# Rescheduling the TensorE column sums for the decay cumulants and the q/k L2 norms inside the attention and projection loop

A Trainium2 kernel in raw Bass, reviewed for correctness before it was run.

## The reference

~~~python
import math
import jax, jax.numpy as jnp
from jax import lax
import numpy as np
D_MODEL = 1024
BATCH = 1
SEQ = 512
DEPTH = 1
MIX_WIDTH = D_MODEL
ATTN_WIDTH = D_MODEL // 2
GDN_WIDTH = MIX_WIDTH - ATTN_WIDTH
DIFF_HEAD_DIM = 128
DIFF_QK_DIM = DIFF_HEAD_DIM // 2
DIFF_HEADS = ATTN_WIDTH // DIFF_HEAD_DIM
ATTN_BLOCK = 128
GDN_HEAD_DIM = 128
GDN_HEADS = GDN_WIDTH // GDN_HEAD_DIM
CONV_WIDTH = 4
GDN_CHUNK = 64
IN_COLS = 3 * ATTN_WIDTH + 4 * GDN_WIDTH + 2 * GDN_HEADS
N_KEYS = 128
N_EXPERTS = N_KEYS * N_KEYS
PEER_HEADS = 8
PEER_TOPK = 16
PEER_KEY_DIM = 256
PEER_HALF = PEER_KEY_DIM // 2
PEER_BLOCK = 128
MOD_CHUNKS = 6
NORM_EPS = 1e-6
NEG_INF = -1e30
kernel_name = "hymba_diffattn_gdn_peer_layer"
def rms_norm(x, gain):
    xf = x.astype(jnp.float32)
    y = xf * lax.rsqrt(jnp.mean(xf * xf, axis=-1, keepdims=True) + NORM_EPS)
    return (y * gain.astype(jnp.float32)).astype(x.dtype)
def l2_norm(x):
    xf = x.astype(jnp.float32)
    return (xf * lax.rsqrt(jnp.sum(xf * xf, axis=-1, keepdims=True) + NORM_EPS)).astype(x.dtype)
def causal_depthwise_conv(x, w):
    C = x.shape[-1]
    return lax.conv_general_dilated(
        x, w[:, None, :].astype(x.dtype), window_strides=(1,),
        padding=[(CONV_WIDTH - 1, 0)], dimension_numbers=("NWC", "WIO", "NWC"),
        feature_group_count=C)
def diff_attention(q, k, v, lam):
    S = q.shape[1]
    H = DIFF_HEADS
    scale = DIFF_QK_DIM ** -0.5
    slopes = 2.0 ** (-8.0 * jnp.arange(1, H + 1, dtype=jnp.float32) / H)
    outs = []
    for blk in range(S // ATTN_BLOCK):
        q0 = blk * ATTN_BLOCK
        kv_len = q0 + ATTN_BLOCK
        qb = q[:, q0:kv_len]
        kb = k[:, :kv_len]
        vb = v[:, :kv_len]
        s = jnp.einsum("bqhmd,bkhmd->bhmqk", qb, kb).astype(jnp.float32) * scale
        rel = (q0 + jnp.arange(ATTN_BLOCK))[:, None] - jnp.arange(kv_len)[None, :]
        bias = jnp.where(rel >= 0, -slopes[:, None, None] * rel, NEG_INF)
        p = jax.nn.softmax(s + bias[None, :, None], axis=-1)
        pd = p[:, :, 0] - lam * p[:, :, 1]
        outs.append(jnp.einsum("bhqk,bkhd->bqhd", pd.astype(v.dtype), vb))
    return jnp.concatenate(outs, axis=1)
def gated_delta_rule_chunked(q, k, v, g, beta):
    out_dtype = v.dtype
    q, k, v, g, beta = (t.astype(jnp.float32) for t in (q, k, v, g, beta))
    B, H, S, dk = k.shape
    dv = v.shape[-1]
    C = GDN_CHUNK
    N = S // C
    q = q * (dk ** -0.5)
    def chunks(t):
        return t.reshape(B, H, N, C, *t.shape[3:])
    q, k, v, g, beta = (chunks(t) for t in (q, k, v, g, beta))
    g = jnp.cumsum(g, axis=-1)
    k_beta = k * beta[..., None]
    v_beta = v * beta[..., None]
    incl = jnp.tril(jnp.ones((C, C), dtype=bool))
    strict = jnp.tril(jnp.ones((C, C), dtype=bool), k=-1)
    gdiff = g[..., :, None] - g[..., None, :]
    decay = jnp.where(incl, jnp.exp(jnp.where(incl, gdiff, 0.0)), 0.0)
    L = jnp.where(strict, jnp.einsum("bhnid,bhnjd->bhnij", k_beta, k) * decay, 0.0)
    rhs = jnp.concatenate([v_beta, k_beta * jnp.exp(g)[..., None]], axis=-1)
    sol = lax.linalg.triangular_solve(L, rhs, left_side=True, lower=True, unit_diagonal=True)
    u, w = sol[..., :dv], sol[..., dv:]
    qk = jnp.einsum("bhnid,bhnjd->bhnij", q, k) * decay
    g_last = g[..., -1]
    def step(state, xs):
        q_c, k_c, u_c, w_c, g_c, gl_c, qk_c = xs
        v_new = u_c - jnp.einsum("bhik,bhkv->bhiv", w_c, state)
        o = (jnp.einsum("bhik,bhkv->bhiv", q_c * jnp.exp(g_c)[..., None], state)
             + jnp.einsum("bhij,bhjv->bhiv", qk_c, v_new))
        k_dec = k_c * jnp.exp(gl_c[..., None] - g_c)[..., None]
        state = state * jnp.exp(gl_c)[..., None, None] + jnp.einsum("bhik,bhiv->bhkv", k_dec, v_new)
        return state, o
    xs = tuple(jnp.moveaxis(t, 2, 0) for t in (q, k, u, w, g, g_last, qk))
    state0 = jnp.zeros((B, H, dk, dv), jnp.float32)
    _, o = lax.scan(step, state0, xs)
    o = jnp.moveaxis(o, 0, 2).reshape(B, H, S, dv)
    return o.astype(out_dtype)
def hybrid_mixer(h, w_in, conv_w, a_log, dt_bias, lambda_q1, lambda_k1, lambda_q2, lambda_k2,
                 attn_norm_gain, gdn_norm_gain, w_out, lambda_init):
    B, S, _ = h.shape
    A, G = ATTN_WIDTH, GDN_WIDTH
    proj = h @ w_in
    qa = proj[..., 0:A].reshape(B, S, DIFF_HEADS, 2, DIFF_QK_DIM)
    ka = proj[..., A:2 * A].reshape(B, S, DIFF_HEADS, 2, DIFF_QK_DIM)
    va = proj[..., 2 * A:3 * A].reshape(B, S, DIFF_HEADS, DIFF_HEAD_DIM)
    lam = (jnp.exp(jnp.sum(lambda_q1.astype(jnp.float32) * lambda_k1.astype(jnp.float32)))
           - jnp.exp(jnp.sum(lambda_q2.astype(jnp.float32) * lambda_k2.astype(jnp.float32)))
           + lambda_init)
    oa = diff_attention(qa, ka, va, lam)
    oa = rms_norm(oa, attn_norm_gain) * (1.0 - lambda_init)
    qkv = jax.nn.silu(causal_depthwise_conv(proj[..., 3 * A:3 * A + 3 * G], conv_w))
    qg = l2_norm(qkv[..., 0:G].reshape(B, S, GDN_HEADS, GDN_HEAD_DIM))
    kg = l2_norm(qkv[..., G:2 * G].reshape(B, S, GDN_HEADS, GDN_HEAD_DIM))
    vg = qkv[..., 2 * G:3 * G].reshape(B, S, GDN_HEADS, GDN_HEAD_DIM)
    z = proj[..., 3 * A + 3 * G:3 * A + 4 * G].reshape(B, S, GDN_HEADS, GDN_HEAD_DIM)
    b_lin = proj[..., 3 * A + 4 * G:3 * A + 4 * G + GDN_HEADS].astype(jnp.float32)
    a_lin = proj[..., 3 * A + 4 * G + GDN_HEADS:].astype(jnp.float32)
    beta = jax.nn.sigmoid(b_lin)
    g = -jnp.exp(a_log.astype(jnp.float32)) * jax.nn.softplus(a_lin + dt_bias.astype(jnp.float32))
    og = gated_delta_rule_chunked(
        qg.transpose(0, 2, 1, 3), kg.transpose(0, 2, 1, 3), vg.transpose(0, 2, 1, 3),
        g.transpose(0, 2, 1), beta.transpose(0, 2, 1))
    og = og.transpose(0, 2, 1, 3)
    og = rms_norm(og, gdn_norm_gain) * jax.nn.silu(z)
    y = jnp.concatenate([oa.reshape(B, S, A), og.reshape(B, S, G)], axis=-1)
    return y @ w_out
def peer_ffn(h, w_query, sub_keys, expert_down, expert_up):
    B, S, D = h.shape
    P = PEER_BLOCK
    K = PEER_TOPK
    blocks = h.reshape((B * S) // P, P, D)
    def block_fn(xb):
        q = (xb @ w_query).reshape(P, PEER_HEADS, 2, PEER_HALF)
        s = jnp.einsum("phcd,hcnd->phcn", q, sub_keys)
        s_top, i_top = lax.top_k(s, K)
        cand = s_top[:, :, 0, :, None] + s_top[:, :, 1, None, :]
        cand_idx = i_top[:, :, 0, :, None] * N_KEYS + i_top[:, :, 1, None, :]
        best, pos = lax.top_k(cand.reshape(P, PEER_HEADS, K * K), K)
        idx = jnp.take_along_axis(cand_idx.reshape(P, PEER_HEADS, K * K), pos, axis=-1)
        gates = jax.nn.softmax(best.astype(jnp.float32), axis=-1).astype(xb.dtype)
        idx = idx.reshape(P, PEER_HEADS * K)
        u = expert_down[idx]
        act = jax.nn.gelu(jnp.einsum("pd,ped->pe", xb, u), approximate=False)
        coef = gates.reshape(P, PEER_HEADS * K) * act
        return jnp.einsum("pe,ped->pd", coef, expert_up[idx])
    return lax.map(block_fn, blocks).reshape(B, S, D)
def setup_inputs(seed: int = 0) -> dict:
    key = jax.random.key(seed)
    ks = jax.random.split(key, 24)
    D = D_MODEL
    def nrm(k, shape, scale):
        return jax.random.normal(k, shape, jnp.float32) * scale
    dt = jnp.exp(jax.random.uniform(ks[10], (DEPTH, GDN_HEADS), jnp.float32,
                                    minval=math.log(1e-3), maxval=math.log(1e-1)))
    return {
        "x": nrm(ks[0], (BATCH, SEQ, D), 1.0),
        "c": nrm(ks[1], (BATCH, D), 1.0),
        "w_mod": nrm(ks[2], (DEPTH, D, MOD_CHUNKS * D), 0.5 * D ** -0.5),
        "b_mod": nrm(ks[3], (DEPTH, MOD_CHUNKS * D), 0.01),
        "pre_mix_gain": 1.0 + nrm(ks[4], (DEPTH, D), 0.02),
        "post_mix_gain": 1.0 + nrm(ks[5], (DEPTH, D), 0.02),
        "pre_ffn_gain": 1.0 + nrm(ks[6], (DEPTH, D), 0.02),
        "post_ffn_gain": 1.0 + nrm(ks[7], (DEPTH, D), 0.02),
        "w_in": nrm(ks[8], (DEPTH, D, IN_COLS), D ** -0.5),
        "conv_w": nrm(ks[9], (DEPTH, CONV_WIDTH, 3 * GDN_WIDTH), CONV_WIDTH ** -0.5),
        "a_log": jnp.log(jax.random.uniform(ks[11], (DEPTH, GDN_HEADS), jnp.float32,
                                             minval=1.0, maxval=16.0)),
        "dt_bias": dt + jnp.log(-jnp.expm1(-dt)),
        "lambda_q1": nrm(ks[12], (DEPTH, DIFF_QK_DIM), 0.1),
        "lambda_k1": nrm(ks[13], (DEPTH, DIFF_QK_DIM), 0.1),
        "lambda_q2": nrm(ks[14], (DEPTH, DIFF_QK_DIM), 0.1),
        "lambda_k2": nrm(ks[15], (DEPTH, DIFF_QK_DIM), 0.1),
        "attn_norm_gain": 1.0 + nrm(ks[16], (DEPTH, DIFF_HEAD_DIM), 0.02),
        "gdn_norm_gain": 1.0 + nrm(ks[17], (DEPTH, GDN_HEAD_DIM), 0.02),
        "w_out": nrm(ks[18], (DEPTH, MIX_WIDTH, D), MIX_WIDTH ** -0.5),
        "w_query": nrm(ks[19], (DEPTH, D, PEER_HEADS * PEER_KEY_DIM), D ** -0.5),
        "sub_keys": nrm(ks[20], (DEPTH, PEER_HEADS, 2, N_KEYS, PEER_HALF), PEER_HALF ** -0.5),
        "expert_down": nrm(ks[21], (DEPTH, N_EXPERTS, D), D ** -0.5),
        "expert_up": nrm(ks[22], (DEPTH, N_EXPERTS, D), D ** -0.5),
    }
def reference(x, c, w_mod, b_mod, pre_mix_gain, post_mix_gain, pre_ffn_gain, post_ffn_gain,
              w_in, conv_w, a_log, dt_bias, lambda_q1, lambda_k1, lambda_q2, lambda_k2,
              attn_norm_gain, gdn_norm_gain, w_out, w_query, sub_keys, expert_down, expert_up):
    for layer in range(DEPTH):
        mod = jax.nn.silu(c) @ w_mod[layer] + b_mod[layer]
        shift_m, scale_m, gate_m, shift_f, scale_f, gate_f = (
            m[:, None, :] for m in jnp.split(mod, MOD_CHUNKS, axis=-1))
        lambda_init = 0.8 - 0.6 * math.exp(-0.3 * layer)
        h = rms_norm(x, pre_mix_gain[layer]) * (1.0 + scale_m) + shift_m
        y = hybrid_mixer(h, w_in[layer], conv_w[layer], a_log[layer], dt_bias[layer],
                         lambda_q1[layer], lambda_k1[layer], lambda_q2[layer], lambda_k2[layer],
                         attn_norm_gain[layer], gdn_norm_gain[layer], w_out[layer], lambda_init)
        x = x + gate_m * rms_norm(y, post_mix_gain[layer])
        h = rms_norm(x, pre_ffn_gain[layer]) * (1.0 + scale_f) + shift_f
        y = peer_ffn(h, w_query[layer], sub_keys[layer], expert_down[layer], expert_up[layer])
        x = x + gate_f * rms_norm(y, post_ffn_gain[layer])
    return x
_drawn_inputs = setup_inputs
def setup_inputs(seed=0):
    import zlib
    import numpy as np
    out = dict(_drawn_inputs(seed))
    spreads = {}
    factors = {'post_ffn_gain': 8.0, 'lambda_q2': 4.591, 'gdn_norm_gain': 3.018}
    for name, (base, spread) in spreads.items():
        noise = np.random.default_rng([zlib.crc32(name.encode()), seed]).standard_normal(out[name].shape)
        drawn = base * np.exp(spread * noise) if base else spread * noise
        out[name] = __import__('jax').numpy.asarray(drawn.astype(out[name].dtype))
    for name, factor in factors.items():
        out[name] = (out[name] * factor).astype(out[name].dtype)
    return out
~~~

## The kernel before

This version passed the check below.

Parts that the change does not touch are left out, as marked.

~~~python
import math
from contextlib import ExitStack
import concourse.bass as bass
from concourse import mybir
F32 = mybir.dt.float32
F32R = mybir.dt.float32r
BF16 = mybir.dt.bfloat16
I32 = mybir.dt.int32
U32 = mybir.dt.uint32
ALU = mybir.AluOpType
ACT = mybir.ActivationFunctionType
AX_X = mybir.AxisListType.X
P = 128
D = 1024
SEQ = 512
KD = D // P
NB = SEQ // P
H = 4
HD = 128
QK = 64
CH = 128
NCH = SEQ // CH
CJ = 64
EPS = 1e-6
NEG = -1e30
LOG_FLOOR = -1e4
LOWEST = -3.4e38
LAMBDA_INIT = 0.8 - 0.6 * math.exp(0.0)
PH = 8
TOPK = 16
N_TILES = 128
T_VA, T_Z, T_KQ, T_GDN, T_OUT, T_QUERY = 0, 4, 8, 16, 28, 36
SLOT0 = T_KQ + 2
N_MOD = 48
T_DOWN = 52
T_UP = T_DOWN + N_TILES
T_ALL = T_UP + N_TILES
RAW = 4
SPLIT = 2
AHEAD = RAW + 2
WSLOT = 4
BEST = (3, 25, 57, 89)
NG = NB - 1
TD = NG * P
ROWS = 8
PICKS = PH * TOPK
APICK = 8
MGROUP = 16
DOWN_BANK = (6, 7, 4, 5)
GATE_TILE = 116
GATE_BANK = (4, 0)
ASQ_STEPS = (1, 4, 7, 8)
CELLS = N_TILES * P * TD
SGROUP = 8
FIRST_PACED, LAST_PACED = 7, 124
POOL_DOWN = 9
LAST = 2
EARLY = 32
GDN_ORDER = (4, 5, 6, 7, 0, 1, 2, 3, 8, 9, 10, 11)
WARM = 11
WARM_QUERY = 6
FINISH = (3, 0, 1, 2)
# ... lines 63 to 65 left out
def build(nc, x, c, mod_tiles, mod_bias_col, gain_cols, in_tiles,
          ba_w, conv_col, a_log, dt_bias, lambdas, head_gain_cols, out_tiles, query_tiles, keys_t,
          expert_tiles, out):
    act_dram = nc.dram_tensor("act_scratch", (N_TILES, P, SEQ), F32).ap()
    gate_flat = nc.dram_tensor("gate_scratch", (CELLS + NG * P * PICKS,), F32).ap()
    gate_dram = gate_flat[0:CELLS].rearrange("(n p t) -> n p t", n=N_TILES, p=P)
    x1_dram = nc.dram_tensor("x1_scratch", (NB, P, D), F32).ap()
    with ExitStack() as ctx:
        def sem(name):
            return ctx.enter_context(nc.semaphore(name))
        cursor = [17408]
        def at(name, shape, dt, offset=None):
            size = 2 if dt == BF16 else 4
            for n in shape[1:]:
                size *= n
            offset = cursor[0] if offset is None else offset
            cursor[0] = offset + (size + 31) // 32 * 32
            assert cursor[0] <= 229344, (name, cursor[0])
# ... lines 84 to 95 left out
        raw = at("raw", [P, RAW, D], F32)
        whi = at("whi", [P, SPLIT, D], F32R)
        wlo = at("wlo", [P, SPLIT, D], F32R)
        acts = cursor[0]
        act_hi = at("act_hi", [P, KD, SEQ], F32R)
# ... lines 101 to 105 left out
        modx = at("modx", [P, 4, D], F32, phase)
        l2r = at("l2r", [P, 8, SEQ], F32, phase)
        modr = at("modr", [P, 8, D], F32)
        cursor[0] -= 4 * D * 4
# ... lines 110 to 123 left out
        TT = at("TT", [P, NB, 512], F32)
        PM = at("PM", [P, NB, 512], F32)
# ... lines 126 to 137 left out
        vnew = at("vnew", [P, 512], F32)
        ones = at("ones", [P, P], F32, cursor[0] - 512 * 4)
        mrow = at("mrow", [P, 576], F32, cursor[0] + 3 * P * 4)
        gsm = at("gsm", [P, 288], F32)
# ... lines 142 to 150 left out
        whi_y = at("whi_y", [P, 2, D // 2], F32R, k_at + 4 * SEQ * 4)
        wlo_y = at("wlo_y", [P, 2, D // 2], F32R)
        LT = at("LT", [P, NB, 512], F32, acts)
        LM = at("LM", [P, NB, 512], F32)
        QKT = at("QKT", [P, NB, 512], F32)
        wT = at("wT", [P, NB, 512], F32)
        egT = at("egT", [P, NB, 512], F32, cursor[0] - NB * 512 * 4)
        carried = vbeta[:, 0, :]
        E = vbeta
        v_copy = {10: state, 11: vnew}
        def out_weights(n):
            if n % 4 >= 2:
                return ((whi_x, wlo_x), (whi_y, wlo_y))[n % 4 - 2]
            return (whi[:, n % SPLIT, :].rearrange("p (a n) -> p a n", a=2),
                    wlo[:, n % SPLIT, :].rearrange("p (a n) -> p a n", a=2))
        def o_hi(k):
            return act_hi[:, k, :] if k < 4 else act_lo[:, k - 4, :]
        def o_lo(k):
            return act_hi[:, k + 4, :] if k < 4 else act_lo[:, k, :]
        M_NOT_AFTER, M_NOT_U, M_U, M_FIRST, MT = 0, 1, 2, 3, 4
        def mask4(m):
            return masks[:, m, :].unsqueeze(1).to_broadcast([P, H, P])
        def by_head(ap):
            return ap.rearrange("p (h n) -> p h n", h=H)
        conv_w = mrow[:, 0:48].rearrange("p (n j) -> p n j", n=12)
        hgain = mrow[:, 48:50]
        lam_in = mrow[:, 304:560]
        lam = mrow[:, 560:564]
        eps_t = small[:, 0:1]
        ssq = small[:, 4:8]
        rstd = small[:, 8:12]
        ssq2 = small[:, 32:40]
        asm = small[:, 40:52].rearrange("p (s v) -> p s v", s=2)
        rx = small[:, 56:60]
        G_BETA, G_Y, G_AY, G_SP, G_LNB, G_A, G_DEC, G_BEXP, G_LOG = range(9)
        G_C, G_B = G_Y, G_AY
        QK_STEPS = (6, 7, 8, 9)
        VK_STEPS = (13, 15, 17, 19)
        V_STEPS = (6, 7, 8, 12)
        CONV_STEPS = {10: (3, 4, 5), 11: (9, 10, 11)}
        CROW_STEPS = (1, 4, 5)
        CEXP_STEPS = (2, 3, 5, 6)
        SUMS_AT = 10
        ROW_BANK = (3, 4, 5, 2)
        GRAM_BANK = (6, 0, 3, 4)
        T1_BANK = (5, 2, 3, 4)
        def g16(i):
            return gsm[:, 16 * i:16 * i + 16]
        g_last = gsm[:, 144:160]
        sums = gsm[:, 216:264]
        cum, cum_last, k_sums, q_sums = (gsm[:, 216 + 16 * i:232 + 16 * i] for i in range(4))
        o_ms = gsm[:, 176:208]
        def heads(g0):
            return o_ms.rearrange("p (b g) -> p b g", b=NB)[:, :, g0:g0 + 4]
        alog4 = gsm[:, 208:212]
        dt4 = gsm[:, 212:216]
        bank = [ctx.enter_context(nc.psum_tensor(f"bank{i}", [P, 512], F32)) for i in range(8)]
        cursor[0] = phase
        S = at("S", [P, NB, 2 * PH, P], F32)
        keys = at("keys", [P, 2 * PH, P], F32)
        qTs = at("qTs", [P, 2, SEQ], F32)
        hfl2 = at("hfl2", [P, 4, SEQ], F32)
        modf = at("modf", [P, 8, D], F32, phase + 32 * 1024)
        zeros = at("zeros", [P, NB * SEQ], F32, kq)
        cursor[0] = phase + 64 * 1024
        whi4 = at("whi4", [P, WSLOT, D], F32R)
        wlo4 = at("wlo4", [P, WSLOT, D], F32R)
        late = cursor[0]
        aout = at("aout", [P, 2, SEQ], F32)
        cand = at("cand", [P, PH, 256], F32)
        match = at("match", [P, PH, TOPK, TOPK], BF16)
        topf = at("topf", [P, 2 * PH, TOPK], BF16)
        best = at("best", [P, PH, TOPK], F32)
        pos = at("pos", [P, P], U32)
        posi = at("posi", [P, P], U32)
        posf = at("posf", [P, P], BF16)
        pick = at("pick", [P, 3, P], F32)
        gsum = at("gsum", [P, 2 * PH], F32)
        esp = at("esp", [P, P], F32)
        first_u = at("first_u", [P, P], U32)
        first_f = at("first_f", [P, P], F32)
        cell = at("cell", [P, P], F32)
        spare = at("spare", [P, P], F32)
        idx_cell = at("idx_cell", [P, NG, P], U32)
        merged = at("merged", [P, NG, P], F32)
# ... lines 236 to 295 left out
        s_bac = sem("ba_columns_copied")
        s_sq = sem("qk_squares")
        s_l2 = sem("q_norm_sums")
        s_l2r = sem("qk_norm_logs")
        s_ce = sem("q_decays_exp")
# ... lines 301 to 304 left out
        s_sc = sem("attn_scores")
        s_mx = sem("attn_max")
        s_ex = sem("attn_exp")
        s_pd = sem("attn_diff")
# ... lines 309 to 385 left out
        def mod_slot(m):
            if m < 16:
                t = modr[:, m % 8, :]
            elif m < 40:
                t = modx[:, m % 4, :] if m % 8 < 4 else modr[:, m % 4, :]
            else:
# ... lines 392 to 397 left out
        def _(sp):
# ... lines 399 to 453 left out
            def down_tiles(t0, count):
                with sp.Fori(0, count // 4) as i:
                    for j in range(4):
# ... lines 457 to 459 left out
                        sp.wait_ge(s_lo, t + (T_DOWN + AHEAD - RAW + 1))
                        slot = (T_DOWN + AHEAD + j) % RAW
                        dq(raw[:, slot, :], expert_tiles[t + AHEAD]).then_inc(s_raw[slot], 16)
            def gates_in(t, j):
                dq(a_in[:, j, :], act_dram[t, :, 0:TD]).then_inc(s_ain[j], 16)
# ... lines 465 to 479 left out
            def up_tile(t, j, raw_more, gates_more):
                slot = (T_UP + AHEAD + j) % RAW
                if raw_more:
                    sp.wait_ge(s_lo, t + (T_UP + AHEAD - RAW + 1))
                    dq(raw[:, slot, :], expert_tiles[t + (N_TILES + AHEAD)]).then_inc(s_raw[slot], 16)
                if gates_more:
                    sp.wait_ge(s_cf, t + RAW)
# ... lines 487 to 497 left out
            for b in FINISH:
                for half in range(2):
                    if b == FINISH[-1] or half == 0:
                        sp.wait_ge(s_yo[b], half + 1)
                    if b == FINISH[-1]:
                        w = slice(half * 512, (half + 1) * 512)
                        dq(out[b][:, w], yo[:, b, w]).then_inc(s_out, 16)
                    elif half == 0:
                        dq(out[b], yo[:, b, :]).then_inc(s_out, 16)
            sp.wait_ge(s_out, 16 * (NB + 1))
        @block.gpsimd
        def _(pool):
            g = nc.gpsimd
            g.memset(ident[:], 0.0)
            g.memset(ones[:], 1.0)
            g.memset(small[:, 0:1], EPS)
            g.iota(xij[:, 0, :], pattern=[[0, P]], base=0, channel_multiplier=1)
# ... lines 515 to 526 left out
            def lo(n, j):
                pool.wait_ge(s_hi, n + 1)
                g.tensor_tensor(wlo[:, j % SPLIT, :], raw[:, j % RAW, :],
                                whi[:, j % SPLIT, :].bitcast(F32), ALU.subtract).then_inc(s_lo, 1)
            def lows(t0, t1):
                with pool.Fori(0, (t1 - t0) // RAW) as i:
# ... lines 533 to 574 left out
            for b in range(NG):
                for k in range(PICKS):
                    if k % MGROUP == 0:
                        pool.wait_ge(s_mrg, (b * PICKS + k) // MGROUP + 1)
                    q = (b * PICKS + k) // SGROUP
                    if k % SGROUP == 0 and q >= 2:
                        pool.wait_ge(s_sct[q % 2], 16 * SGROUP * (q // 2))
                    paced = [FIRST_PACED + m * (LAST_PACED - FIRST_PACED) // (NG * PICKS)
# ... lines 583 to 585 left out
                    g.indirect_dma_start(
                        out=gate_cells,
                        out_offset=bass.IndirectOffsetOnAxis(ap=idx_cell[:, b, k:k + 1], axis=0),
                        in_=merged[:, b, k:k + 1], in_offset=None).then_inc(s_sct[q % 2], 16)
            def gather_acts(q):
                if q >= 2:
                    pool.wait_ge(s_csp, q - 1)
                for k in range(q * APICK, (q + 1) * APICK):
                    g.indirect_dma_start(
                        out=asp[:, k:k + 1], out_offset=None, in_=act_cells,
                        in_offset=bass.IndirectOffsetOnAxis(ap=idx_act[:, k:k + 1], axis=0)
                    ).then_inc(s_asp[q % 2], 16)
            def gather_rows(q):
                for k in range(q * APICK, (q + 1) * APICK):
                    if k >= ROWS:
                        pool.wait_ge(s_axpy, k - ROWS + 1)
                    g.indirect_dma_start(
                        out=rows[:, k % ROWS, :], out_offset=None, in_=expert_rows,
                        in_offset=bass.IndirectOffsetOnAxis(ap=idx_row[:, k:k + 1], axis=0)
                    ).then_inc(s_rowl[k % ROWS // 2], 16)
# ... lines 606 to 614 left out
        def _(act):
            sc = nc.scalar
            def hi(n):
# ... lines 618 to 622 left out
                if T_QUERY + 2 <= n < T_QUERY + 4:
                    act.wait_ge(s_used, T_QUERY)
                elif n >= SPLIT:
                    act.wait_ge(s_used, n - SPLIT + 1)
                sc.copy(whi[:, n % SPLIT, :], raw[:, n % RAW, :]).then_inc(s_hi, 1)
            act.wait_ge(s_pool, 1)
            sc.activation(rx[:, 0:1], eps_t, ACT.Silu)
# ... lines 630 to 677 left out
            def shifted(half, buf):
                for k in range(KD + 1):
                    if k < KD and k % 2 == 0:
                        act.wait_ge(s_xT, KD * half + k + 1)
                        act.wait_ge(s_cols, 6)
# ... lines 683 to 719 left out
            def exps(i):
                act.wait_ge(s_mx, i + 1)
                n = (i % NB + 1) * P
                for m in range(2):
# ... lines 724 to 733 left out
            for s in range(T_OUT - SLOT0):
# ... lines 735 to 738 left out
                if s == H * NB:
                    act.wait_ge(s_used, T_OUT - 1)
                    sc.copy(v_copy[10][:], bank[T_OUT % 2][:]).then_inc(s_vc, 1)
                    act.wait_ge(s_oa, SUMS_AT + 1)
                    sc.activation(k_sums, k_sums, ACT.Ln, bias=eps_t).then_inc(s_l2r, 1)
                    act.wait_ge(s_l2, 1)
                    sc.activation(q_sums, bank[2][:, 0:16], ACT.Ln, bias=eps_t).then_inc(s_l2r, 1)
                if s < H * NB:
                    exps(s)
                if 1 <= s <= H * NB:
                    copy_t(s - 1)
                if s in (10, 14):
                    g = (s - 10) // 4
                    c0 = GDN_ORDER[4 * g]
                    act.wait_ge(s_conv, 4 * g + 4)
                    sc.activation(qkvT[:, c0:c0 + 4, :], qkvT[:, c0:c0 + 4, :],
                                  ACT.Silu).then_inc(s_silu, 1)
                    if g == 0:
                        act.wait_ge(s_modu, 40)
                if s in (11, 14):
                    g = (s - 11) // 3
                    c0 = GDN_ORDER[4 * g]
                    act.wait_ge(s_silu, g + 1)
                    for n in range(c0, c0 + 4):
                        sc.activation(l2r[:, n, :], qkvT[:, n, :], ACT.Square).then_inc(s_sq, 1)
            act.wait_ge(s_gcol2, 1)
            sc.activation(g16(G_BEXP), g16(G_B), ACT.Exp)
# ... lines 766 to 954 left out
            gate_copy(1)
            down_tiles(GATE_TILE, N_TILES - 4 - GATE_TILE)
            def round_coef(t, j):
                act.wait_ge(s_cf, t + 1)
                sc.copy(chi[:, j % WSLOT, :], coef[:, j % WSLOT, :]).then_inc(s_chi, 1)
            for j in range(4):
                hi_of_down(0, j, N_TILES - 4)
                gelu_of(0, j, N_TILES - 4)
                if j >= 1:
                    round_coef(j - 1, j - 1)
            def up_ahead(t, i, j, more):
                if more:
                    act.wait_ge(s_used, t + T_UP)
                    round_coef(t + 3, j + 3)
                    n = T_UP + 3 + j
                    act.wait_ge(s_raw[n % RAW], i * 16 + 16 * (n // RAW + 1))
                    sc.copy(whi4[:, n % WSLOT, :], raw[:, n % RAW, :]).then_inc(s_hi, 1)
            with act.Fori(0, N_TILES // 4 - 1) as i:
                for j in range(4):
                    up_ahead(i * 4 + j, i, j, True)
            up_ahead(N_TILES - 4, N_TILES // 4 - 1, 0, True)
            def out_square(b, half):
                w = slice(half * 512, (half + 1) * 512)
                return sc.activation(ysq[:, b, w], ysp[:, w] if b == NG else bank[2 * b + half][:],
                                     ACT.Square, accum_out=ssq2[:, 2 * b + half:2 * b + half + 1])
            for n, b in enumerate(FINISH):
                for half in range(2):
                    if b < NG:
                        act.wait_ge(s_yb, NB - 1 + 2 * b + half + 1)
                    elif half == 0:
                        act.wait_ge(s_axpy, PICKS)
                    last = out_square(b, half)
                    if half == 0:
                        last.then_inc(s_ysq, 1)
                last.then_inc(s_yq, 1)
                act.wait_ge(s_ym, NB + n + 1)
                sc.activation(rstd[:, b:b + 1], rstd[:, b:b + 1], ACT.Sqrt).then_inc(s_yr, 1)
        @block.tensor
        def _(pe):
            mm = nc.tensor.matmul
            def split_wait(n):
                pe.wait_ge(s_lo, n + 1)
            def column_tile(slot, out_bank, h_low=None, whi=whi, wlo=wlo, between=None):
                for k in range(KD):
                    if between is not None and k in (2, 4):
                        between(k - 2)
                    if h_low is not None:
                        pe.wait_ge(s_hlo, h_low + k + 1)
                    w = slice(k * P, (k + 1) * P)
                    mm(out_bank[:], whi[:, slot, w], act_hi[:, k, :], start=(k == 0), stop=False)
                    mm(out_bank[:], whi[:, slot, w], act_lo[:, k, :], start=False, stop=False)
                    last = mm(out_bank[:], wlo[:, slot, w], act_hi[:, k, :], start=False,
                              stop=(k == KD - 1))
                last.then_inc(s_used, 1)
            def natural_tile(slot, q, banks):
                for b in range(NB):
                    for kk in range(2):
                        k = 2 * q + kk
                        w = slice(kk * 512, (kk + 1) * 512)
                        a = slice(b * P, (b + 1) * P)
                        mm(banks[b][:], act_hi[:, k, a], whi[:, slot, w], start=(k == 0), stop=False)
                        mm(banks[b][:], act_hi[:, k, a], wlo[:, slot, w], start=False, stop=False)
                        last = mm(banks[b][:], act_lo[:, k, a], whi[:, slot, w], start=False,
                                  stop=(k == KD - 1))
                last.then_inc(s_used, 1)
            pe.wait_ge(s_pool, 1)
            pe.wait_ge(s_crow, 16)
            for half in range(2):
                last = mm(bank[half][:], ones[0:1, :], c_row[0:1, half * 512:(half + 1) * 512],
                          start=True, stop=True)
            last.then_inc(s_cb, 1)
            for _ in range(WARM):
                mm(bank[2][:, 0:P], ident[:], ident[:], start=True, stop=True)
            pe.wait_ge(s_cc, 1)
            pe.wait_ge(s_dg, 1)
            for k in range(KD):
                for b in range(NB):
                    last = mm(bank[k][:, b * P:(b + 1) * P], xn[:, b, k * P:(k + 1) * P], diag[:, b, :],
                              start=True, stop=True)
                last.then_inc(s_xT, 1)
            def natural_by_block(q):
                for kk in range(2):
                    k = 2 * q + kk
                    pe.wait_ge(s_hlo, k + 1)
                    w = slice(kk * 512, (kk + 1) * 512)
                    for b in range(NB):
                        a = slice(b * P, (b + 1) * P)
                        mm(bank[b][:], act_hi[:, k, a], whi[:, 0, w], start=(k == 0), stop=False)
                        mm(bank[b][:], act_hi[:, k, a], wlo[:, 0, w], start=False, stop=False)
                        last = mm(bank[b][:], act_lo[:, k, a], whi[:, 0, w], start=False, stop=False)
                last.then_inc(s_used, 1)
            for n in range(T_KQ):
# ... lines 1047 to 1051 left out
                else:
                    pe.wait_ge(s_hlo, n // 2 * 2 + 2)
                    natural_tile(n % SPLIT, n // 2, bank[4:8] if n % 2 else bank[0:4])
            pe.wait_ge(s_nat, NB)
            pe.wait_ge(s_bas, 2)
            for k in range(KD):
                mm(bank[2][0:8, :], baw_hi[:, k, :], act_hi[:, k, :], start=(k == 0), stop=False)
                mm(bank[2][0:8, :], baw_hi[:, k, :], act_lo[:, k, :], start=False, stop=False)
                last = mm(bank[2][0:8, :], baw_lo[:, k, :], act_hi[:, k, :], start=False,
                          stop=(k == KD - 1))
            last.then_inc(s_baT, 1)
            for n in range(T_KQ, SLOT0):
                split_wait(n)
                column_tile(n % SPLIT, bank[n % 2])
            pe.wait_ge(s_bac, 1)
            for b in range(NB):
                last = nc.tensor.transpose(bank[3][:, b * 8:b * 8 + 8], baT[:, b * P:(b + 1) * P],
                                           ident[0:8, 0:8])
            last.then_inc(s_ba, 1)
            def scores(i):
                h, b = divmod(i, NB)
                if i == 0:
                    pe.wait_ge(s_lam, 2)
                if i == 1:
                    pe.wait_ge(s_nat, 2 * NB)
                if b == 0:
                    pe.wait_ge(s_kq, 2 * h + 2)
                if i >= 2:
                    pe.wait_ge(s_mx, i - 1)
                for m in range(2):
                    r = slice(m * QK, (m + 1) * QK)
                    last = mm(bank[2 + 2 * (i % 2) + m][:, 0:(b + 1) * P], qaT[r, h, b * P:(b + 1) * P],
                              kaT[r, h, 0:(b + 1) * P], start=True, stop=True)
                last.then_inc(s_sc, 1)
            def transposes(i):
                pe.wait_ge(s_pd, i + 1)
                if i >= 1:
                    pe.wait_ge(s_ptc, i)
                for j in range(i % NB + 1):
                    last = nc.tensor.transpose(bank[6][:, j * P:(j + 1) * P],
                                               pr[:, i % 2, 0, j * P:(j + 1) * P], ident[:])
                last.then_inc(s_pt, 1)
            def values(i):
                h, b = divmod(i, NB)
                pe.wait_ge(s_ptc, i + 1)
                if i >= 1:
                    pe.wait_ge(s_oa, i)
                if i == SUMS_AT:
                    pe.wait_ge(s_sq, 4)
                    mm(bank[7][:, P:P + 16], masks[:, M_U, :], g16(G_LOG), start=True, stop=True)
                    mm(bank[7][:, P + 16:P + 32], ones[:], g16(G_LOG), start=True, stop=True)
                    norm_sums(4, bank[7], P + 32)
                for j in range(b + 1):
                    last = mm(bank[7][:, 0:HD], pT[:, i % 2, j * P:(j + 1) * P],
                              va[:, j, h * HD:(h + 1) * HD], start=(j == 0), stop=(j == b))
                last.then_inc(s_av, 1)
            def norm_sums(c0, to, w0):
                for t in range(NB):
                    for h in range(H):
                        w = w0 + 4 * t + h
                        last = mm(to[:, w:w + 1], l2r[:, c0 + h, t * P:(t + 1) * P], ones[:, 0:1],
                                  start=True, stop=True)
                return last
            def blk(t):
                return slice(t * P, (t + 1) * P)
            def hs(h):
                return slice(h * HD, (h + 1) * HD)
            def rows_of(column, t, to):
                for h in range(H):
                    last = mm(to[:, hs(h)], g16(column)[:, 4 * t + h:4 * t + h + 1].to_broadcast([P, P]),
                              ident[:], start=True, stop=True)
                last.then_inc(s_row, 1)
            def grams(t0):
                for t in (t0, t0 + 1):
                    if t == 1:
                        pe.wait_ge(s_vc, 1)
                    if t >= 2:
                        pe.wait_ge(s_du[0], t - 1)
                    for h in range(H):
                        last = mm(bank[GRAM_BANK[t]][:, hs(h)], qkvT[:, 4 + h, blk(t)], qkvT[:, 4 + h, blk(t)],
                                  start=True, stop=True)
                    last.then_inc(s_kg, 1)
            for s in range(T_OUT - SLOT0):
                n = SLOT0 + s
                split_wait(n)
                if n - 2 < T_GDN:
                    pe.wait_ge(s_kq, n - 2 - T_KQ + 1)
                else:
                    pe.wait_ge(s_conv, n - 2 - T_GDN + 1)
                if n == T_OUT - 1:
                    pe.wait_ge(s_gcol2, 1)
                    pe.wait_ge(s_mx, H * NB)
                    for t in range(NB):
                        if t == NB - 1:
                            pe.wait_ge(s_l2r, 2)
                        rows_of(G_B, t, bank[ROW_BANK[t]])
                    values(s - 2)
                    column_tile(n % SPLIT, bank[n % 2], between=grams)
                else:
                    column_tile(n % SPLIT, bank[n % 2])
                if s < H * NB:
                    scores(s)
                if s == H * NB:
                    pe.wait_ge(s_sq, 8)
                    pe.wait_ge(s_mx, H * NB - 1)
                    norm_sums(0, bank[2], 0).then_inc(s_l2, 1)
                if 1 <= s <= H * NB:
                    transposes(s - 1)
                if 2 <= s <= H * NB:
                    values(s - 2)
            def first_transposes(t):
                pe.wait_ge(s_t0, t + 1)
                for h in range(H):
                    last = nc.tensor.transpose(bank[T1_BANK[t]][:, hs(h)], TT[:, t, hs(h)], ident[:])
                last.then_inc(s_t1, 1)
            def c_rows(t):
                if t == 0:
                    pe.wait_ge(s_gcol2, 2)
                    pe.wait_ge(s_oa, H * NB)
                elif t >= 2:
                    pe.wait_ge(s_ce, t - 1)
                rows_of(G_C, t, bank[7 - t % 2])
            first_transposes(0)
            first_transposes(1)
            c_rows(0)
            def qk_products(t):
                if t < 2:
                    pe.wait_ge(s_ce, 3 + t)
                else:
                    pe.wait_ge(s_vtd, t - 1)
                for h in range(H):
                    last = mm(bank[7 - t % 2][:, hs(h)], qkvT[:, 4 + h, blk(t)], qkvT[:, h, blk(t)],
                              start=True, stop=True)
                last.then_inc(s_kg, 1)
            def vk_transposes(t):
                if t == 0:
                    pe.wait_ge(s_silu, 3)
                pe.wait_ge(s_vtd, NB + t)
                for h in range(H):
                    nc.tensor.transpose(bank[6][:, hs(h)], qkvT[:, 8 + h, blk(t)], ident[:])
                for h in range(H):
                    last = nc.tensor.transpose(bank[7][:, hs(h)], qkvT[:, 4 + h, blk(t)], ident[:])
                last.then_inc(s_vt, 1)
            def level_p(n):
                t = n % NB
                pe.wait_ge(s_lm, n + 1)
                if n < NB:
                    pe.wait_ge(s_td, n + 1)
# ... lines 1200 to 1250 left out
            for n in range(6 * NB + 1):
                if n < 5 * NB:
                    level_p(n)
                elif n < 6 * NB:
                    join_p(n - 5 * NB)
                if 1 <= n <= 5 * NB:
                    level_t(n - 1)
                elif n > 5 * NB:
                    join_t(n - 5 * NB - 1)
                if n == 1:
# ... lines 1261 to 1328 left out
            def out_tile(n):
# ... lines 1330 to 1332 left out
                for b in range(NB):
                    if n == T_OUT and b == 2:
                        pe.wait_ge(s_oc, NCH)
                    for kk in range(2):
# ... lines 1337 to 1363 left out
            for b in range(NB - 1):
                pe.wait_ge(s_xs, b + 1)
                for k in range(KD - 1):
                    if b == 0 and k >= 5:
                        pe.wait_ge(s_x1[k - 4], 1)
                    nc.tensor.transpose(bank[k][:, blk(b)], xs2[:, b, blk(k)], ident[:])
# ... lines 1370 to 1401 left out
            for n in range(2, 17):
                if n < 16:
                    split_wait(T_QUERY + n)
                    if n >= 4:
                        pe.wait_ge(s_qT, n - 3)
                    column_tile(n % SPLIT, bank[n % 4])
                for m in range(2) if n == 2 else (n - 1,):
                    key_scores(m)
            def down_tile(i, j, free):
                t = i * 4 + j
                pe.wait_ge(s_lo, t + (T_DOWN + 1))
                if free:
                    pe.wait_ge(s_act, t - 3)
                column_tile(j, bank[DOWN_BANK[j]], None, whi4, wlo4)
            for j in range(4):
                if DOWN_BANK[j] == 4:
# ... lines 1418 to 1438 left out
            def up_tile(t, j, start):
                pe.wait_ge(s_lo, t + (T_UP + 1))
                pe.wait_ge(s_clo, t + 1)
                for b in range(NG):
                    if start and b == 2:
                        pe.wait_ge(s_act, N_TILES)
                    for half in range(2):
# ... lines 1446 to 1454 left out
            for b in range(NG):
                for half in range(2):
                    for t in range(N_TILES - LAST, N_TILES):
                        if b == 0 and half == 0:
                            pe.wait_ge(s_lo, t + (T_UP + 1))
                            pe.wait_ge(s_clo, t + 1)
# ... lines 1461 to 1463 left out
        def _(dve):
# ... lines 1465 to 1476 left out
            for k in range(6):
                ts(xk[:, k * P:(k + 1) * P], xo, k, None, ALU.logical_shift_right)
            v.drain()
            ts(masks[:, M_FIRST, :], xk[:, 0:P], 1, None, ALU.is_equal)
            ts(masks[:, MT:MT + 6, :], xk[:, 0:6 * P].rearrange("p (k n) -> p k n", k=6), 1, None,
               ALU.is_equal)
            v.drain()
# ... lines 1484 to 1514 left out
            def weight_low(n):
                dve.wait_ge(s_hi, n + 1)
                tt(wlo[:, n % SPLIT, :], raw[:, n % RAW, :], whi[:, n % SPLIT, :].bitcast(F32),
                   ALU.subtract).then_inc(s_lo, 1)
            for b in range(2, NB):
# ... lines 1520 to 1527 left out
            for b in range(NB):
                last = ts(diag[:, b, :], ident[:], rstd[:, b:b + 1], None, ALU.mult)
            last.then_inc(s_dg, 1)
            mod_tile(0)
# ... lines 1532 to 1541 left out
            for q in range(1, 4):
                for m in range(4 * q, 4 * q + 4):
                    if m >= 5:
                        mod_tile(m)
                    if q >= 2 and m == 4 * q + 1:
                        weight_low(2 * q - 1)
                mod_columns(0, 2 * q, 2 * q + 2)
# ... lines 1549 to 1560 left out
            def conv_part(n, ps, j):
                c = GDN_ORDER[n]
                o = qkvT[:, c, :]
                if j == 3:
                    return ts(o, ps, conv_w[:, c, 3:4], None, ALU.mult)
                s = 3 - j
                v.drain()
# ... lines 1568 to 1579 left out
            v.tensor_reduce(lam[:, 0:2], l64[:, 0:2, :], AX_X, ALU.add).then_inc(s_lam, 1)
            ts(hgain[:, 0:1], hgain[:, 0:1], 1.0 - LAMBDA_INIT, None, ALU.mult)
            dve.wait_ge(s_baT, 1)
            v.tensor_copy(baT[:], bank[2][0:8, :]).then_inc(s_bac, 1)
# ... lines 1584 to 1598 left out
            dve.wait_ge(s_lame, 2)
            ts(g16(G_BETA), g16(G_BETA), 1.0, None, ALU.add)
            ts(g16(G_LNB), g16(G_LNB), -1.0, LOG_FLOOR, ALU.mult, ALU.max)
            stt(out=g16(G_SP), in0=g16(G_Y), scalar=0.0, in1=g16(G_SP), op0=ALU.max, op1=ALU.add)
# ... lines 1603 to 1606 left out
            def biased(i):
# ... lines 1608 to 1616 left out
                for m in range(2):
                    last = v.tensor_tensor_reduce(
                        out=pr[:, i % 2, m, 0:n], in0=bank[2 + 2 * (i % 2) + m][:, 0:n],
                        in1=bias[:, h % 2, 512 - n:512], scale=-1.0, scalar=3e38,
                        op0=ALU.add, op1=ALU.min, accum_out=asm[:, i % 2, m:m + 1])
                last.then_inc(s_mx, 1)
            def difference(i):
                n = (i % NB + 1) * P
# ... lines 1625 to 1628 left out
                tt(a[:, 1:2], a[:, 1:2], lam[:, 2:3], ALU.mult)
                ts(pr[:, i % 2, 0, 0:n], pr[:, i % 2, 0, 0:n], a[:, 0:1], None, ALU.mult)
                v.drain()
                stt(out=pr[:, i % 2, 0, 0:n], in0=pr[:, i % 2, 1, 0:n], scalar=a[:, 1:2],
                    in1=pr[:, i % 2, 0, 0:n], op0=ALU.mult, op1=ALU.add).then_inc(s_pd, 1)
            def attn_out(i):
                h, b = divmod(i, NB)
                dve.wait_ge(s_av, i + 1)
                if i == SUMS_AT:
                    v.tensor_copy(sums, bank[7][:, P:P + 48])
                v.tensor_copy(onat[:, b, h * HD:(h + 1) * HD],
# ... lines 1640 to 1647 left out
            def q_column():
                dve.wait_ge(s_l2r, 2)
                stt(out=g16(G_C), in0=q_sums, scalar=-0.5, in1=cum, op0=ALU.mult, op1=ALU.add)
                v.drain()
                ts(g16(G_C), g16(G_C), math.log(HD ** -0.5), None, ALU.add).then_inc(s_gcol2, 1)
            def decay_args(out, t, row_bank, mask):
                for h in range(H):
# ... lines 1655 to 1851 left out
            v.drain()
            ts(xs2[:, NB - 1, :], xn[:, NB - 1, :], rx[:, NB - 1:NB], None, ALU.mult).then_inc(s_xs1, 1)
            for k in range(0, KD, 2):
                dve.wait_ge(s_xT, KD + k + 2)
# ... lines 1856 to 1862 left out
            def splits(count):
                for _ in range(count):
# ... lines 1865 to 1870 left out
                    split[0] += 1
            def top16(lists, between):
                half = len(lists) // 2
                def maxima(part, w):
# ... lines 1875 to 2028 left out
            def add_row(k):
# ... lines 2030 to 2037 left out
                if k == 0:
                    ts(ysp[:], rows[:, 0, :], c, None, ALU.mult).then_inc(s_axpy, 1)
                else:
                    stt(out=ysp[:], in0=rows[:, k % ROWS, :], scalar=c, in1=ysp[:], op0=ALU.mult,
# ... lines 2042 to 2086 left out
def kernel(**inputs):
# ... lines 2088 to 2101 left out
    A = 512
# ... lines 2103 to 2130 left out
    for name, v in arrays.items():
        v = np.ascontiguousarray(v)
        feed[f"in_{name}"] = v
        args.append(nc.dram_tensor(f"in_{name}", v.shape, mb.dt.from_np(v.dtype), kind="ExternalInput").ap())
    out = nc.dram_tensor("out", (NB, P, D), mb.dt.from_np(np.dtype("float32")), kind="ExternalOutput").ap()
# ... lines 2136 to 2139 left out
~~~

## The change

The small fp32 matmuls that form the gate cumulative sums and the squared norms of k used to run in one burst before one attention value product, and the squared norms of q ran in a second burst after a projection tile. The change spreads them. The gate sums go ahead of value product 9 and one 128-token block of k sums goes ahead of each of products 10 to 13, with a single copy out of PSUM at `SUMS_AT = 13`. The q sums are slotted between the k-steps of the projection tile at step 16, through a `between` hook that now takes its positions as an argument.

~~~diff
--- before.py
+++ after.py
@@ -189,9 +189,9 @@
         V_STEPS = (6, 7, 8, 12)
         CONV_STEPS = {10: (3, 4, 5), 11: (9, 10, 11)}
         CROW_STEPS = (1, 4, 5)
         CEXP_STEPS = (2, 3, 5, 6)
-        SUMS_AT = 10
+        SUMS_AT = 13
         ROW_BANK = (3, 4, 5, 2)
         GRAM_BANK = (6, 0, 3, 4)
         T1_BANK = (5, 2, 3, 4)
         def g16(i):
@@ -993,12 +993,12 @@
         def _(pe):
             mm = nc.tensor.matmul
             def split_wait(n):
                 pe.wait_ge(s_lo, n + 1)
-            def column_tile(slot, out_bank, h_low=None, whi=whi, wlo=wlo, between=None):
+            def column_tile(slot, out_bank, h_low=None, whi=whi, wlo=wlo, between=None, at=(2, 4)):
                 for k in range(KD):
-                    if between is not None and k in (2, 4):
-                        between(k - 2)
+                    if between is not None and k in at:
+                        between(k - at[0])
                     if h_low is not None:
                         pe.wait_ge(s_hlo, h_low + k + 1)
                     w = slice(k * P, (k + 1) * P)
                     mm(out_bank[:], whi[:, slot, w], act_hi[:, k, :], start=(k == 0), stop=False)
@@ -1095,24 +1095,31 @@
                 h, b = divmod(i, NB)
                 pe.wait_ge(s_ptc, i + 1)
                 if i >= 1:
                     pe.wait_ge(s_oa, i)
-                if i == SUMS_AT:
-                    pe.wait_ge(s_sq, 4)
+                if i == SUMS_AT - NB:
                     mm(bank[7][:, P:P + 16], masks[:, M_U, :], g16(G_LOG), start=True, stop=True)
                     mm(bank[7][:, P + 16:P + 32], ones[:], g16(G_LOG), start=True, stop=True)
-                    norm_sums(4, bank[7], P + 32)
+                if SUMS_AT - NB < i <= SUMS_AT:
+                    norm_sums(4, bank[7], P + 32, i - SUMS_AT + NB - 1)
                 for j in range(b + 1):
                     last = mm(bank[7][:, 0:HD], pT[:, i % 2, j * P:(j + 1) * P],
                               va[:, j, h * HD:(h + 1) * HD], start=(j == 0), stop=(j == b))
                 last.then_inc(s_av, 1)
-            def norm_sums(c0, to, w0):
-                for t in range(NB):
-                    for h in range(H):
-                        w = w0 + 4 * t + h
-                        last = mm(to[:, w:w + 1], l2r[:, c0 + h, t * P:(t + 1) * P], ones[:, 0:1],
-                                  start=True, stop=True)
+            def norm_sums(c0, to, w0, t):
+                if t == 0:
+                    pe.wait_ge(s_sq, 4 if c0 else 8)
+                for h in range(H):
+                    w = w0 + 4 * t + h
+                    last = mm(to[:, w:w + 1], l2r[:, c0 + h, t * P:(t + 1) * P], ones[:, 0:1],
+                              start=True, stop=True)
                 return last
+            def q_sums(k):
+                if k == 0:
+                    pe.wait_ge(s_mx, H * NB - 1)
+                last = norm_sums(0, bank[2], 0, k // 2)
+                if k == 6:
+                    last.then_inc(s_l2, 1)
             def blk(t):
                 return slice(t * P, (t + 1) * P)
             def hs(h):
                 return slice(h * HD, (h + 1) * HD)
@@ -1146,16 +1153,14 @@
                             pe.wait_ge(s_l2r, 2)
                         rows_of(G_B, t, bank[ROW_BANK[t]])
                     values(s - 2)
                     column_tile(n % SPLIT, bank[n % 2], between=grams)
+                elif s == H * NB:
+                    column_tile(n % SPLIT, bank[n % 2], between=q_sums, at=(1, 3, 5, 7))
                 else:
                     column_tile(n % SPLIT, bank[n % 2])
                 if s < H * NB:
                     scores(s)
-                if s == H * NB:
-                    pe.wait_ge(s_sq, 8)
-                    pe.wait_ge(s_mx, H * NB - 1)
-                    norm_sums(0, bank[2], 0).then_inc(s_l2, 1)
                 if 1 <= s <= H * NB:
                     transposes(s - 1)
                 if 2 <= s <= H * NB:
                     values(s - 2)
~~~

## The check

The check is the build for the chip, then a run in the instruction-level simulator with its race detector on. The run must end, and the outputs must be finite and agree with the reference within bounds. The ways it can end:

A. it passes
B. a data race: two accesses to the same memory (SBUF, PSUM or DRAM) that nothing orders, a PSUM bank conflict among them
C. a semaphore race: a wait that different increments can meet, or an increment or clear that is not ordered with a wait and can change what the wait sees
D. deadlock or hang: instructions wait on each other for ever, whether the build finds the cycle, the simulator stops, or the run times out
E. NaN or inf turns up in an output or on the way
F. wrong values: finite, but they differ from the reference by more than the check allows
G. a read of memory that was never written or still holds another tile's data, or an access out of bounds
H. the build refuses the kernel: no space, an operand or instruction that the hardware rules do not allow, or a check of the builder such as low-precision accumulation
I. the chip stops the program with an error

## The review, before the run

**Indices.** With `SUMS_AT = 13` and `NB = 4`, the cumulant matmuls run at i = 9. `SUMS_AT - NB < i <= SUMS_AT` gives i = 10..13 and t = `i - SUMS_AT + NB - 1` = 0..3. All 16 k columns, `P + 32` to `P + 47`, are written before `v.tensor_copy(sums, bank[7][:, P:P + 48])` at i = 13. For q, `at=(1, 3, 5, 7)` passes 0, 2, 4, 6, so `k // 2` is 0..3. `s_l2` is incremented once, at k == 6, on the last q matmul. The default `at=(2, 4)` still gives `grams` 0 and 2.

**Bank 7, now holding partial results over five value products.** Each product writes columns 0 to 127; the sums sit in 128 to 175. The `start=(j == 0)` of every product clears the bank's written-bits but not its data, as the Trainium skill's PSUM page states. Every sum is one complete `start=True, stop=True` matmul, so none needs its bit later. The old code already ran a value group over finished sums before the copy. No sum falls inside an open value group, because all are issued before the j loop.

PE against DVE: each `values(i)` waits `s_oa >= i`, so `attn_out(i-1)` has finished reading before any write to the bank. The sums copy precedes the signalling `onat` copy in the DVE queue, and `values(14)` waits `s_oa >= 14`.

**Bank 2 inside tile 26.** The open accumulation is in bank 26 % 2 = 0, so the q matmuls' `start=True` cannot touch it. The last scores in bank 2 were i = 14; i = 15 uses banks 4 and 5. `pe.wait_ge(s_mx, H * NB - 1)` orders the write after `biased(14)`. It cannot block: `transposes(14)` at step 15 already waited `s_pd >= 15`, which implies that maximum. ACT reads after `s_l2`, and `rows_of(G_B, 3, bank[2])` still waits `s_l2r >= 2`.

**Squares.** ACT adds 4 to `s_sq` at step 11 (k) and 4 at step 14 (q). `4 if c0 else 8` at t == 0 matches, and later blocks follow in PE program order. The wait for 8 now sits in the middle of tile 26. ACT step 14 needs `exps(14)`, `copy_t(13)` and `s_conv >= 8`, all from PE steps up to 14. Tile 26 itself already waited `s_conv >= 9`. No cycle.

**Gate sums one product earlier.** `g16(G_LOG)` belongs to the DVE gate arithmetic, which appears before the attention helpers. PE has waited `s_oa >= 9` from that in-order queue. The masks and `ones` are set up early. `ones` overlaps `vnew`, which is `v_copy[11]` and takes tile 27, so it is overwritten only after these uses.

**l2r lifetime.** The k half is read until step 15 instead of step 12. The q half was already live until step 16, and ACT writes only `l2r[0:4]` at step 14, so the halves stay disjoint.

**ACT wait.** `act.wait_ge(s_oa, SUMS_AT + 1)` is now 14. `attn_out(13)` needs `values(13)` at PE step 15, before tile 26 ends, so PE cannot close a cycle. ACT's own `copy_t(14)` and `exps(15)` are issued at step 15, before this wait.

**Names.** `def q_sums` is local to the tensor function. ACT and DVE still see the outer `q_sums` slice. `at` is shadowed only inside `column_tile`.

**Numerics.** The same matmuls run on the same operands.

**Least trusted.** The DVE step loop is not shown. If it waited for `s_l2r` before `attn_out(13)`, the new ACT wait would close a cycle. If it read `cum` at a fixed step tuned to 10, the value would be unwritten. The natural order places the k column at step 16 or later, after `attn_out(13)`, and `s_l2r` rises only at ACT step 16, so both look unlikely.

Chances: A 91, B 2, C 1, D 3, E 0.5, F 1, G 1, H 0.4, I 0.1.

Forecast: A.

## The result

The version passed the check. It also gave the right result on a Trainium2 chip.

## An earlier try

An earlier version of this change failed with a data race:

~~~text
PsumBankConflict: PSUM bank conflict (core 0): DVE READ(bank7) and the earlier PE WRITE(bank7) both use PSUM bank 7, partitions 0-31, and nothing orders them: the earlier instruction is PE instruction #734 and engine DVE is only synchronized with PE instructions through #707. Two engines may not access one 2048-byte PSUM bank within the same 32-partition quadrant at the same time, reads included and whether or not their bytes overlap (here partitions 0-127 on PE and 0-127 on DVE): the bank is one single-ported RAM per partition and the hardware does not arbitrate. On trn2 the NEFF runs to completion and NRT reports TRAINIUM_NC_ERROR_TYPE_PSUM_COLLISION (NRT_EXEC_COMPLETED_WITH_ERR, code 1004), a colliding read can return corrupted data and a colliding Activation or DVE write is mostly dropped; measured for every pairing of a PE write, an Activation read or write and a DVE read or write in one block, clean across quadrants and across banks. Order the two with a semaphore wait, or put them on different banks. (neuron-cc's scheduler fences such pairs, in a pass concourse does not run; Tile serializes the accesses to each PSUM bank.)
[cut]
~~~

From that version to this one:

~~~diff
--- before.py
+++ after.py
@@ -184,19 +184,19 @@
         rx = small[:, 56:60]
         G_BETA, G_Y, G_AY, G_SP, G_LNB, G_A, G_DEC, G_BEXP, G_LOG = range(9)
         G_C, G_B = G_Y, G_AY
         QK_STEPS = (6, 7, 8, 9)
         VK_STEPS = (13, 15, 17, 19)
         V_STEPS = (6, 7, 8, 12)
         CONV_STEPS = {10: (3, 4, 5), 11: (9, 10, 11)}
         CROW_STEPS = (1, 4, 5)
         CEXP_STEPS = (2, 3, 5, 6)
-        SUMS_AT = 11
+        SUMS_AT = 13
         ROW_BANK = (3, 4, 5, 2)
         GRAM_BANK = (6, 0, 3, 4)
         T1_BANK = (5, 2, 3, 4)
         def g16(i):
             return gsm[:, 16 * i:16 * i + 16]
         g_last = gsm[:, 144:160]
         sums = gsm[:, 216:264]
         cum, cum_last, k_sums, q_sums = (gsm[:, 216 + 16 * i:232 + 16 * i] for i in range(4))
         o_ms = gsm[:, 176:208]
@@ -1090,36 +1090,36 @@
                 for j in range(i % NB + 1):
                     last = nc.tensor.transpose(bank[6][:, j * P:(j + 1) * P],
                                                pr[:, i % 2, 0, j * P:(j + 1) * P], ident[:])
                 last.then_inc(s_pt, 1)
             def values(i):
                 h, b = divmod(i, NB)
                 pe.wait_ge(s_ptc, i + 1)
                 if i >= 1:
                     pe.wait_ge(s_oa, i)
-                if i == SUMS_AT:
+                if i == SUMS_AT - NB:
                     mm(bank[7][:, P:P + 16], masks[:, M_U, :], g16(G_LOG), start=True, stop=True)
                     mm(bank[7][:, P + 16:P + 32], ones[:], g16(G_LOG), start=True, stop=True)
+                if SUMS_AT - NB < i <= SUMS_AT:
+                    norm_sums(4, bank[7], P + 32, i - SUMS_AT + NB - 1)
                 for j in range(b + 1):
                     last = mm(bank[7][:, 0:HD], pT[:, i % 2, j * P:(j + 1) * P],
                               va[:, j, h * HD:(h + 1) * HD], start=(j == 0), stop=(j == b))
                 last.then_inc(s_av, 1)
             def norm_sums(c0, to, w0, t):
                 if t == 0:
                     pe.wait_ge(s_sq, 4 if c0 else 8)
                 for h in range(H):
                     w = w0 + 4 * t + h
                     last = mm(to[:, w:w + 1], l2r[:, c0 + h, t * P:(t + 1) * P], ones[:, 0:1],
                               start=True, stop=True)
                 return last
-            def k_sums_between(k):
-                norm_sums(4, bank[7], P + 32, k // 2)
-            def q_sums_between(k):
+            def q_sums(k):
                 if k == 0:
                     pe.wait_ge(s_mx, H * NB - 1)
                 last = norm_sums(0, bank[2], 0, k // 2)
                 if k == 6:
                     last.then_inc(s_l2, 1)
             def blk(t):
                 return slice(t * P, (t + 1) * P)
             def hs(h):
                 return slice(h * HD, (h + 1) * HD)
@@ -1148,22 +1148,20 @@
                 if n == T_OUT - 1:
                     pe.wait_ge(s_gcol2, 1)
                     pe.wait_ge(s_mx, H * NB)
                     for t in range(NB):
                         if t == NB - 1:
                             pe.wait_ge(s_l2r, 2)
                         rows_of(G_B, t, bank[ROW_BANK[t]])
                     values(s - 2)
                     column_tile(n % SPLIT, bank[n % 2], between=grams)
-                elif s == SUMS_AT + 2:
-                    column_tile(n % SPLIT, bank[n % 2], between=k_sums_between, at=(1, 3, 5, 7))
                 elif s == H * NB:
-                    column_tile(n % SPLIT, bank[n % 2], between=q_sums_between, at=(1, 3, 5, 7))
+                    column_tile(n % SPLIT, bank[n % 2], between=q_sums, at=(1, 3, 5, 7))
                 else:
                     column_tile(n % SPLIT, bank[n % 2])
                 if s < H * NB:
                     scores(s)
                 if 1 <= s <= H * NB:
                     transposes(s - 1)
                 if 2 <= s <= H * NB:
                     values(s - 2)
             def first_transposes(t):
~~~

## Why

The evidence is one pass, in the simulator and on a Trainium2 chip, and one failed earlier placement of the same k sums. That pair decides the main point: where bank 7 is written relative to the wait on DVE.

**Bank 7, k sums.** `attn_out(i)` reads bank 7 on DVE after `dve.wait_ge(s_av, i + 1)`. In the passing version every k block is issued inside `values(i)`, after `pe.wait_ge(s_oa, i)`. PE therefore writes the new columns only after `attn_out(i-1)` is done, and `attn_out(i)` starts only after the product that follows them.

The earlier try put the same matmuls in `k_sums_between`, inside the tile at `s == SUMS_AT + 2`, which is step 13 with `SUMS_AT = 11`. In PE order, `values(10)` ends step 12, then comes that tile, and only later in step 13 comes `values(11)` with its `s_oa` wait. The sums thus stood after the `s_av` increment that releases `attn_out(10)` and before the wait that shows it finished.

The tool's report fits that pair of accesses: DVE "is only synchronized with PE instructions through #707", and the write is #734. If #707 closes `values(10)` and waits are not numbered, the next matmuls are 3 + 4 + 6 + 4 + 6 + 4 = 27, so #734 is the last of the third k block. The columns were disjoint, which does not help, because the conflict is per bank and 32-partition quadrant.

**The choice of 13.** With `SUMS_AT = 13`, the t = 0 block and its wait for `s_sq` of 4 fall in `values(10)` at step 12, the same step as before the change. ACT issues those squares at its step 11.

Keeping 11 with the new placement would put t = 0 in `values(8)` at PE step 10. ACT's squares come after its `exps(11)`, which waits for the maxima of scores 11, and PE issues `scores(11)` at step 11, after the blocked wait. By the printed code that is a deadlock (not run).

**One copy of all the sums.** Gate sums are written at i = 9, k blocks at i = 10 to 13, and `sums` is copied at i = 13. `pe.wait_ge(s_oa, i)` in `values(14)` keeps later writes behind that copy. ACT follows through `act.wait_ge(s_oa, SUMS_AT + 1)`, which moves with the constant. With a literal left at 11, that wait would no longer have covered the copy that ACT's logarithm of `k_sums` needs (not run).

**Data between products.** Each value product has `start=(j == 0)`, which clears written-bits over the bank but leaves data in place. The sums are finished single matmuls, so they survive the value products that follow them, five for the gate sums. The right results agree with this.

**Bank 2, q sums.** These do stay between the k-steps of a tile. They are ordered behind DVE's reads of bank 2 because `q_sums` carries its own guard, `pe.wait_ge(s_mx, H * NB - 1)`, at k == 0. The last scores in bank 2 are i = 14, and the maximum that reads them makes `s_mx` 15. The open tile at step 16 accumulates in bank 0. `s_l2` rises once, on the last block.

**Not settled.** No timing is shown, so it is unknown whether the spread saves anything. The earlier try stopped at bank 7, so it says nothing about the q sums. The order of steps in the DVE loop is left out above; only the pass vouches for it.

## On a chip

Here the chip run was made and gave the right result, so little about the correctness of this version is left open. In general a simulator pass does not establish timing, and the Trainium skill's PSUM page says the hardware neither arbitrates nor stalls on a bank collision, so one right run on a chip would not by itself prove the ordering; that rests on the waits in the code and the race detector.

## The review in hindsight

The forecast was right. The step that decided it was "each `values(i)` waits `s_oa >= i`, so `attn_out(i-1)` has finished reading before any write to the bank". The earlier try failed for lack of exactly that order on bank 7. The review also separated the q sums correctly: they sit inside a tile, and it named the `s_mx` wait that guards them.

It checked the square counts against steps and found no cycle at the wait for 8, but did not say that the constant 13 is what keeps the first `s_sq` wait at step 12. Its remark that the gate sums may run one product earlier rests on where the `G_LOG` arithmetic stands, and the line that writes it is left out above; the pass supports the conclusion. The place it trusted least, the DVE step loop, was a fair choice, since nothing printed could close it.

## What to carry to other kernels

When small matmuls are moved to other places in their engine's queue, find for each one the waits before it in that queue, and check that they cover every earlier access by another engine to the whole PSUM bank, not only to the columns written. Check too that the next such access waits for the matmul. A gap between k-steps of an unrelated tile may lie between the increment that releases a reader and the wait that shows it finished. If the work must go there, give it its own wait, as the q sums have, and check that this wait closes no cycle and that the tile's open accumulation is in another bank.
